# Decoder step with pooling, dilated attention, gates and a squared-ReLU feed-forward

A Trainium2 kernel in Tile, and a series of changes to it. Each change is traced through the code, then its result is given.

The kernel normalizes the tokens, runs a pooling branch and three dilated attention groups, mixes the branches through gates, and applies a squared-ReLU feed-forward whose matmuls use block sums of the weights. Operands are split into high and low parts and multiplied in three passes on TensorE, while VectorE and ScalarE move the results out of PSUM. The feed-forward is a queue of steps: `run` issues loads up to eight steps ahead and weight preparation up to two steps ahead of each step's matmuls and post work. The first five up groups do `p1` and `p2` early in steps 0 to 9, store the results to DRAM, and `back` reloads them for the remaining steps. Rotating tags (`t1`, `t2`, `raw`, `x`), the five weight spots and tracked dependencies order the reuse of memory, and the cache-shift DMAs on the GpSimd queue are paced by entries of `late`.

## The inputs

The reference program's inputs, by name, type and shape:

~~~text
x_prompt: float32 [1, 1024, 1024]
x_sample: float32 [8, 8, 1024]
state_pool: float32 [1, 8, 15, 512]
cache_kv1: float32 [1, 8, 128, 2, 4, 64]
cache_kv2: float32 [1, 8, 512, 2, 4, 64]
cache_kv3: float32 [1, 8, 2048, 2, 4, 64]
ln1: float32 [1, 1024]
w_in: float32 [1, 1024, 4864]
q_norm: float32 [1, 12, 64]
k_norm: float32 [1, 12, 64]
pool_lin: float32 [1, 4, 128, 128]
pool_scale: float32 [1, 512]
w_pa: float32 [1, 512, 1024]
w_pb: float32 [1, 256, 1024]
w_o: float32 [1, 1024, 1024]
ln2: float32 [1, 1024]
w_up: float32 [1, 1024, 4096]
w_down: float32 [1, 4096, 1024]
~~~

## The kernel

This version passes the check below. Parts that the changes do not touch are left out, as marked.

~~~python
from contextlib import ExitStack
import concourse.bass as bass
import concourse.tile as tile
from concourse import mybir
from concourse._compat import with_exitstack
F32 = mybir.dt.float32
F32R = mybir.dt.float32r
AF = mybir.ActivationFunctionType
ALU = mybir.AluOpType
AX = mybir.AxisListType
PSUM = bass.MemoryType.PSUM
DRAM = bass.MemoryType.DRAM
P = 128
D = 1024
SEQ = 1024
NB, NT = 8, 8
TOK = SEQ + NB * NT
KD = D // P
CH = 384
CHUNKS = ((0, 384), (384, 384), (768, 320))
EPS = 1e-6
NEG = -1.0e30
WIN = (128, 512, 2048)
DIL = (1, 4, 16)
HD = 64
KPC = 4
H = TOK // 2
Q = TOK // 4
NG = 16
FIRST = 5
@with_exitstack
def decoder_step(ctx, tc, i, o):
    nc = tc.nc
    v_, s_, g_, t_ = nc.vector, nc.scalar, nc.gpsimd, nc.tensor
    dma = nc.sync.dma_start
    dma_st = nc.sync.dma_start
    def pool(name, bufs=1, **kw):
        return ctx.enter_context(tc.tile_pool(name=name, bufs=bufs, **kw))
    turn = {}
    def rr(p, shape, dt, name, tag, bufs):
        n = turn[p, tag] = turn.get((p, tag), -1) + 1
        return p.tile(shape, dt, name=name, tag=f"{tag}.{n % bufs}", bufs=1)
    cp = pool("const")
    cst = cp.tile([P, i["consts"].shape[1]], F32, name="cst")
    cols = cp.tile([P, i["cols"].shape[1]], F32, name="cols")
    off = [0]
    def take(n):
        r = cst[:, off[0]:off[0] + n]
        off[0] += n
        return r
    ident, m1, m3, halves, hmask, icnt, ms0, ms1, hsel, bsel = (take(n) for n in (128, 256, 128, 64, 1, 15, 136, 136, 4, 4))
    ln1, ln2, pscale, wqc = cols[:, 0:8], cols[:, 8:16], cols[:, 16:20], cols[:, 20:26]
    ones = cp.tile([P, P], F32, name="ones")
    mhalf = cp.tile([P, 8], F32, name="mhalf")
    wqs = cp.tile([P, 6], F32, name="wqs")
    wqk = cp.tile([P, 6], F32, name="wqk")
    xms = cp.tile([P, 9], F32, name="xms")
    rtok = [cp.tile([P, 9], F32, name=f"rtok{g}") for g in range(3)]
    xeps = [cp.tile([P, 9], F32, name=f"xeps{g}") for g in range(3)]
# ... lines 60 to 62 left out
    NS = NT * NB
    acts = ExitStack()
    actp = acts.enter_context(tc.tile_pool(name="act", bufs=1, side="right"))
    act_t = [actp.tile([P, KD, TOK], F32R, name=f"act{hl}") for hl in range(2)]
# ... lines 67 to 69 left out
    def part4(c):
        return slice(CHUNKS[c][0] // 4, (CHUNKS[c][0] + CHUNKS[c][1]) // 4)
    def pieces(c):
        c0, n = CHUNKS[c]
        for q in range(4):
            a, b = max(c0, q * R4), min(c0 + n, (q + 1) * R4)
            if a < b:
                yield slice(a - c0, b - c0), slice(a, b), slice(4 * (a - q * R4) + q, 4 * (b - 1 - q * R4) + q + 1, 4)
    def as4(t):
        return t.rearrange("p (q l) -> p q l", q=4)
    def from4(t, sub="p r l -> p l r"):
        return t.rearrange("p (r l) -> p r l", r=4).rearrange(sub)
    wp = pool("w")
    places = wp.tile([P, 3, 2, 2048], F32R, name="places")
    place = [0]
    throttle = []
    def split(dst_hi, dst_lo, src):
        ins = s_.activation(dst_hi, src, AF.Copy)
        v_.tensor_tensor(dst_lo, src, dst_hi.bitcast(F32), op=ALU.subtract)
        return ins
    def fetch(src, name, a):
        raw = rr(wp, [P, 512], F32, name=f"raw_{name}_{a}", tag="raw", bufs=3)
        dma(raw, src[:, a:a + 512])
        return raw
    coming_up = []
    def ask_ahead():
        for p in coming_up[:3]:
            if p["raw"] is None:
                p["raw"] = fetch(p["src"], p["name"], p["a"])
    def line_up(src, name, *after):
        wt = places[:, place[0] % 3]
        place[0] += 1
        for a, key in zip(range(0, src.shape[1], 512), after):
            coming_up.append(dict(src=src, name=name, a=a, key=key, wt=wt, raw=None))
        ask_ahead()
        return wt
    def feed():
        while coming_up and coming_up[0]["key"] in ends_of:
# ... lines 108 to 111 left out
            if p["a"] + 512 == p["src"].shape[1]:
                throttle.append(ins)
            ask_ahead()
    def panel(src, name, between=None, after=None):
# ... lines 116 to 118 left out
        for a in range(0, n, 512):
# ... lines 120 to 123 left out
            if after is not None:
                behind_pe(ins, after[a // 512])
        throttle.append(ins)
        return wt
    def by_k(wt, kb=KD):
        return wt.rearrange("p s (k n) -> p s k n", k=kb)
    PASSES = ((0, 0), (0, 1), (1, 0))
    last_mm = [None]
    def behind_pe(ins, mm=None):
        tc.add_manual_dep(ins.ins, (mm or last_mm[0]).ins.name,
                          mybir.DependencyInfo(mybir.DependencyClass.Sync, mybir.DependencyReason.DATA), reason="pace")
# ... lines 135 to 144 left out
    o_d = [None] + [dp.tile([P, 4, 2, R4 - 16], F32, name=f"o_d{g}") for g in (1, 2)]
    st_d = [None] + [dp.tile([SEQ, 8], F32, name=f"st_d{g}") for g in (1, 2)]
    amix_d = dp.tile([P, 4, 4, R4], F32, name="amix_d")
    attn_d = dp.tile([P, 2, 4, R4], F32, name="attn_d")
    mix_d = [dp.tile([P, 2, 6, CH], F32, name=f"mix_d{c}") for c in range(3)]
    r_d = dp.tile([TOK], F32, name="r_d")
    h_d = dp.tile([KD, P, TOK], F32, name="h_d")
    u_d = dp.tile([KD, P, H], F32, name="u_d")
    z_d = dp.tile([NG, P, 7, H], F32, name="z_d")
    p_d = dp.tile([FIRST, P, H], F32, name="p_d")
    new_d = dp.tile([NT, NB, 768], F32, name="new_d")
    so_d = [dp.tile([NT, NB, 4, 66], F32, name=f"so_d{g}") for g in range(2)]
    accs = ExitStack()
    acc_p = accs.enter_context(tc.tile_pool(name="acc", bufs=1, space=PSUM))
    spare, held = [0], [0]
    def bank(name):
        held[0] = (held[0] + 1) % 4
        return acc_p.tile([P, 512], F32, name=name, tag=f"acc.{held[0]}", bufs=1)
    def short(name):
        spare[0] = (spare[0] + 1) % 4
        if spare[0] == 4:
            return acc_p.tile([P, 512], F32, name=name, tag="acc.3", bufs=1)
        return ps.tile([P, 512], F32, name=name, tag=f"t.{spare[0]}", bufs=1)
    def short4(name):
        return short(name).rearrange("p (a b) -> p a b", a=4)
    def acc_tile(name, tag="acc", bufs=4):
        return rr(acc_p, [P, 512], F32, name, tag, bufs)
    def spread(dg, r, c, out):
        n = CHUNKS[c][1]
        v_.tensor_tensor(dg, ident.unsqueeze(1).to_broadcast([P, 3, P]),
                         r[:, 3 * c:3 * c + 3].unsqueeze(2).to_broadcast([P, 3, P]), op=ALU.mult)
        t_.matmul(out[:, :n], ones, dg.rearrange("p b t -> p (b t)")[:, :n], start=True, stop=True)
# ... lines 177 to 179 left out
    xp = pa.enter_context(tc.tile_pool(name="pooling", bufs=1, side="right", reuse_waits="tile"))
    ap0 = pb.enter_context(tc.tile_pool(name="att0", bufs=1, reuse_waits="tile"))
    xq = px.enter_context(tc.tile_pool(name="xp", bufs=1, reuse_waits="tile"))
    def win(name):
        return rr(xp, [P, LS], F32, name, "win", 2)
    states = xp.tile([P, 4, 15 * NB], F32, name="states")
    ends = xp.tile([P, 4, 15], F32, name="ends")
    ps = px.enter_context(tc.tile_pool(name="ps_a", bufs=1, space=PSUM))
    rb_s = xp.tile([P, TOK], F32, name="rb_s")
    smp_t = ap0.tile([P, KD, 2 * NS], F32R, name="smp_t", tag="smp")
    def sample_rows():
        for s in range(2):
            for k in range(KD):
                behind_pe(v_.tensor_copy(smp_t[:, k, s * NS:(s + 1) * NS].rearrange("p (l r) -> p l r", r=4),
                                         act4[s][k][:, :, SEQ // 4:].bitcast(F32).rearrange("p r l -> p l r")))
# ... lines 195 to 206 left out
    def square_x(c):
        t = [xs[c, "t", j] for j in range(4)]
        for j in (3, 0, 1, 2):
            behind_pe(s_.activation(t[j], t[j], AF.Square))
        for j in range(3):
            g_.tensor_tensor(t[3], t[3], t[j], op=ALU.add)
    def split_x(c, k):
        c0, n = CHUNKS[c]
        hi, lo = (act4[s][k][:, :, part4(c)] for s in range(2))
        x = xs[c, k].rearrange("p (l r) -> p r l", r=4)
        s_.activation(hi, x, AF.Copy, scale=ln1[:, k:k + 1])
        v_.scalar_tensor_tensor(lo, x, ln1[:, k:k + 1], hi.bitcast(F32), op0=ALU.mult, op1=ALU.subtract)
    def first(j):
        if j:
            load_x(0, j)
        else:
            dma(xs[0, 1], i["xT"][:, 1, :CH])
        split_x(0, 2 * j)
        split_x(0, 2 * j + 1)
    L = 15 + SEQ
    LS = L + NB * 23
# ... lines 228 to 252 left out
    def open_ext(g):
        exts[g] = rr(xp, [P, LS], F32, name=f"ext{g}", tag="ext", bufs=4)
        v_.memset(exts[g][:, :15], 0.0)
# ... lines 256 to 260 left out
    def x_sums(c):
# ... lines 262 to 267 left out
        for b in range(3):
            w = min(P, n - b * P)
            col = slice(3 * c + b, 3 * c + b + 1)
            v_.tensor_scalar(xms[:w, col], rt[b][:w], 1.0 / D, EPS, op0=ALU.mult, op1=ALU.add)
            g_.tensor_tensor(rtok[0][:w, col], xms[:w, col], mhalf[:w, :1], op=ALU.pow)
            v_.tensor_scalar(xeps[0][:w, col], xms[:w, col], EPS, None, op0=ALU.mult)
    def x_spread(c):
        c0, n = CHUNKS[c]
        bc = short(f"bcx{c}")
        spread(win(f"dgs{c}")[:, :3 * P].rearrange("p (b t) -> p b t", b=3), rtok[0], c, bc)
        s_.copy(as4(rb_s)[:, :, part4(c)], bc[:, :n].rearrange("p (l q) -> p q l", q=4))
    def by_residue():
        X = xms[:, :8].unsqueeze(2)
        mvs = win("mv")[:, :3 * P]
        moves = []
        for g, w in ((2, 16), (1, 32)):
            n = P // w
            run = xp.tile([P, w], F32, name=f"run{g}")
            v_.tensor_reduce(run, ident.rearrange("p (m r) -> p m r", r=n), axis=AX.X, op=ALU.add)
            if g == 2:
                to = xp.tile([P, n], F32, name="to2")
# ... lines 289 to 295 left out
        for g, n, mv, to in moves:
# ... lines 297 to 299 left out
            xg = xp.tile([P, 8], F32, name=f"xg{g}")
            v_.tensor_copy(xg.rearrange("p (r h) -> p r h", r=n), mt.rearrange("p (h r) -> p r h", r=n))
            g_.tensor_tensor(rtok[g][:, :8], xg, mhalf, op=ALU.pow)
            v_.tensor_scalar(xeps[g][:, :8], xg, EPS, None, op0=ALU.mult)
    v_.memset(rtok[0], 0.0)
# ... lines 305 to 341 left out
    def soon(*fs):
        if fs:
            later.append(lambda: (fs[0](), soon(*fs[1:])))
    def flush():
        while later:
            later.pop(0)()
    soon(lambda: next(moving, None), lambda: x_spread(0), lambda: x_spread(1), lambda: x_spread(2),
         lambda: dma_st(r_d.unsqueeze(0), rb_s[:1]))
    def pooling(g, res):
# ... lines 351 to 371 left out
        fx = xp.tile([P, 15], F32, name=f"fx{g}", tag="fx")
        behind_pe(v_.tensor_tensor(fx[:, :w - 1], ssum[:, :w - 1], icnt[:, :w - 1], op=ALU.mult))
        v_.tensor_tensor(a[:, :w - 1], fx[:, :w - 1], a[:, :w - 1], op=ALU.subtract)
        v_.scalar_tensor_tensor(a[:, w - 1:], ssum[:, w - 1:], 1.0 / w, a[:, w - 1:], op0=ALU.mult, op1=ALU.subtract)
        v_.scalar_tensor_tensor(smp[:, :, 15:], cur[:, L:].rearrange("p (b t) -> p b t", b=NB)[:, :, 15:], 1.0 / w,
                                smp[:, :, 15:], op0=ALU.mult, op1=ALU.subtract)
        res.append((a, smp[:, :, 15:].rearrange("p b t -> p t b")))
        if g < 3:
# ... lines 380 to 402 left out
    ap1 = pb.enter_context(tc.tile_pool(name="att1", bufs=1, reuse_waits="tile"))
    ap = pb.enter_context(tc.tile_pool(name="att", bufs=1, reuse_waits="tile"))
    ps = pb.enter_context(tc.tile_pool(name="ps_b", bufs=1, space=PSUM, reuse_waits="tile"))
    amp = pam.enter_context(tc.tile_pool(name="amix", bufs=1, reuse_waits="tile"))
    lin = amp.tile([P, 4, P], F32, name="lin")
# ... lines 408 to 411 left out
        def run():
            yield from gen
            done.add(tag)
# ... lines 415 to 420 left out
    def step():
        for f in [later.pop(0) for _ in range(len(later))]:
            f()
        for r in list(active):
            if next(r, True):
                active.remove(r)
        cool[0] -= 1
        for r in waiting[:2]:
            if r not in primed:
                primed.add(r)
                next(r)
        if waiting and cool[0] <= 0:
            r = waiting.pop(0)
            if not next(r, True):
                active.append(r)
            cool[0] = 2
    def qkv_tiles(name, sample):
        qk = rr(ap1, [P, 512], F32, name=f"qk{name}", tag="qk", bufs=2)
        if sample:
            return qk, rr(ap1, [P, 256], F32, name=f"v{name}", tag="vs", bufs=2)
        return qk, rr(ap, [P, 256], F32, name=f"v{name}", tag="v", bufs=4)
    def block_cols(g, blk, s, k):
        if g == 0:
            return nat[s, k]
        if g == 1:
            return act4[s][k][:, blk // 2, blk % 2 * P:(blk % 2 + 1) * P]
        return act4[s][k][:, blk // 2, blk % 2:2 * P:2]
    def res8(blk):
        return blk // 2 + 4 * (blk % 2)
# ... lines 450 to 458 left out
    def qkv_part(g, wts, blk, name, tiles, js, middle=None):
# ... lines 460 to 465 left out
        N = 256 * len(js)
        at = places[:, wts[js[0]]:wts[js[-1]] + 1:max(1, wts[js[-1]] - wts[js[0]])]
        def rhs(s, k):
            return at[:, :, s, k * 256:(k + 1) * 256]
# ... lines 470 to 484 left out
        if js[0] < 2:
            ms = rr(ap1, [P, 8], F32, name=f"ms{name}_{js[0]}", tag="ms", bufs=4)
            r = rr(ap1, [P, 8], F32, name=f"mr{name}_{js[0]}", tag="mr", bufs=4)
            H = 4 * len(js)
# ... lines 489 to 493 left out
            v_.tensor_scalar(ms[:n, :H], ms[:n, :H], 1.0 / HD, xeps[go][:n, col:col + 1], op0=ALU.mult, op1=ALU.add)
            g_.tensor_tensor(r[:n, :H], ms[:n, :H], mhalf[:n, :H], op=ALU.pow)
            def scale():
                for u, j in enumerate(js):
# ... lines 498 to 515 left out
    def attention(g, b, keys, qT, name):
# ... lines 517 to 519 left out
        W = nk * P
# ... lines 521 to 566 left out
    sta = [None] + [ap.tile([P, 8, 8], F32, name=f"sta{g}") for g in (1, 2)]
    pair = {}
    def weights(u):
        nm, den = md[:, 2 * u:2 * u + 2, :, :4], md[:, 2 * u:2 * u + 2, :, 4:]
        mm = ap2.tile([P, 2, 4], F32, name=f"cm{u}", tag="cm2")
        e = ap2.tile([P, 2, 3, 4], F32, name=f"ce{u}", tag="ce2")
        w = ap2.tile([P, 2, 3, 4], F32, name=f"cw{u}", tag="cw2")
        hl = ap2.tile([P, 2, 2, 3, 4], F32R, name=f"hl{u}", tag="hl")
        over = lambda t: t.unsqueeze(2).to_broadcast([P, 2, 3, 4])
        behind_pe(v_.tensor_reduce(mm, nm.rearrange("p b g h -> p b h g"), axis=AX.X, op=ALU.min))
        v_.tensor_tensor(e, over(mm), nm, op=ALU.subtract)
        s_.activation(e, e, AF.Exp)
        v_.tensor_tensor(w, e, den, op=ALU.mult)
        v_.tensor_reduce(mm, w.rearrange("p b g h -> p b h g"), axis=AX.X, op=ALU.add)
        v_.reciprocal(mm, mm)
        v_.tensor_tensor(w, e, over(mm), op=ALU.mult)
        s_.copy(hl[:, :, 0], w)
        v_.tensor_tensor(hl[:, :, 1], w, hl[:, :, 0].bitcast(F32), op=ALU.subtract)
        return hl.rearrange("p b s g h -> p b (s g h)").bitcast(F32)
    def weigh(oc, e):
        for g in range(3):
            v_.tensor_tensor(oc[g], oc[g], e[:, g, :].unsqueeze(2).to_broadcast([P, 4, HD]), op=ALU.mult)
        v_.tensor_tensor(oc[0], oc[0], oc[1], op=ALU.add)
        v_.tensor_tensor(oc[0], oc[0], oc[2], op=ALU.add)
# ... lines 591 to 665 left out
    def sample_own_keys(qs):
        g = 2
        sc = sp1.tile([P, 65, 4], F32, name="sc", tag="sc")
# ... lines 669 to 671 left out
        for j in js:
            t = loaded.pop()
            loaded.append(piece(0, j + KPC, f"k{j + KPC}") if j + KPC < 64 else piece(1, 0, "v0"))
            for n in range(KPC):
                behind_pe(g_.tensor_tensor(t[:, n], t[:, n], qs[:, :256], op=ALU.mult))
            yield
            behind_pe(v_.tensor_reduce(sc[:, j:j + KPC, :].rearrange("p i h -> p (i h)"),
                                       t.rearrange("p i (h d) -> p (i h) d", h=4), axis=AX.X, op=ALU.add))
        st2 = sp1.tile([P, 2, 256], F32, name="ss", tag="ss")
# ... lines 681 to 693 left out
        for j in js:
# ... lines 695 to 697 left out
            for n in range(KPC):
                tv = t[:, n].rearrange("p (h d) -> p h d", h=4)
                behind_pe(g_.tensor_tensor(tv, tv, sc[:, j + n, :].unsqueeze(2).to_broadcast([P, 4, HD]), op=ALU.mult))
            yield
            if j:
# ... lines 703 to 708 left out
    def sample_shared_keys(g, qk, vt):
        R = DIL[g]
        U = NT // R
# ... lines 712 to 750 left out
        qkn = sp.tile([P, 4, 64], F32, name=f"qkn{g}", tag=f"qkn{g}")
# ... lines 752 to 755 left out
        def coming(n):
            for m in range(n, n + deep + 1):
                ask(m)
            prepare(n)
            if deep:
                prepare(n + 1)
        def scores(n):
            bg, _, r = order[n]
            if r == 0:
                ps_[bg] = rest[:, :136] if bg and deep else sp.tile([P, 136], F32, name=f"p{g}{bg}", tag="sp")
# ... lines 766 to 777 left out
        def turned(bg):
# ... lines 779 to 783 left out
            pT = sp.tile([P, 4, R, 32], F32, name=f"pTs{g}{bg}", tag="spT")
# ... lines 785 to 792 left out
        def own_sequence(bg):
            v_.memset(px[bg], 0.0)
            v_.tensor_tensor(px[bg].rearrange("p (t b) -> p t b", t=NT)[:, :, 4 * bg:4 * bg + 4],
                             ps_[bg][:, 128:].unsqueeze(2).to_broadcast([P, NT, 4]),
                             bsel.unsqueeze(1).to_broadcast([P, NT, 4]), op=ALU.mult)
# ... lines 798 to 809 left out
        def out(bg, od):
# ... lines 811 to 813 left out
            def store():
                for _ in range(7 if g and bg else 1):
                    yield
                for b in range(4):
                    behind_pe(dma_st(so_d[g][:, 4 * bg + b], ob[32 * b:32 * b + 32]))
            start(store(), (g, "out", bg), now=True)
            if bg:
                start(sample_back(g), (g, "back"), now=True)
        if deep:
            px = [rest[:, 136:200], rest[:, 200:264]]
            pn = rest[:NS, 264:392]
        for n, (bg, kv, r) in enumerate(order):
            coming(n)
            if r == 0 and kv:
# ... lines 828 to 834 left out
                od = sp.tile([P, 4, HD], F32, name=f"od{g}{bg}", tag="od")
# ... lines 836 to 847 left out
    def sample_back(g):
        for _ in range(8 if g else 2):
            yield
        behind_pe(dma(osm[:64, g], so_d[g].rearrange("t b h c -> (t b) h c")))
    extra = []
    def sample_finish():
# ... lines 854 to 861 left out
        for op in (ALU.min, ALU.add):
# ... lines 863 to 867 left out
            if op == ALU.min:
                v_.tensor_tensor(e, mm.unsqueeze(1).to_broadcast([P, 3, 4]), nm, op=ALU.subtract)
                s_.activation(e, e, AF.Exp)
                v_.tensor_tensor(w, e, den, op=ALU.mult)
# ... lines 872 to 882 left out
        out = ap2.tile([P, 8, NS // 4], F32, name="sat", tag="sat")
# ... lines 884 to 887 left out
    def own_step(every):
        count[0] += 1
        if count[0] % every == 0:
            if next(own_keys, True) is not None and (2, "own") not in done:
                done.add((2, "own"))
# ... lines 893 to 914 left out
    for g in (2, 1, 0):
        nq = i["qk_norm"]
        if g == 1:
# ... lines 918 to 921 left out
            ap2 = pb2.enter_context(tc.tile_pool(name="att2", bufs=1, reuse_waits="tile"))
            sp1 = psm.enter_context(tc.tile_pool(name="smp1", bufs=1, side="right", reuse_waits="tile"))
            np_ = psm2.enter_context(tc.tile_pool(name="nat", bufs=1, side="right", reuse_waits="tile"))
            sp = psm2.enter_context(tc.tile_pool(name="smp2", bufs=1, side="right", reuse_waits="tile"))
            keys = np_.tile([P, 2048], F32, name="keys", tag="nat")
            rest = keys[:, 3 * 4 * 136:]
            extra = [keys[:, n * 4 * 136:(n + 1) * 4 * 136] for n in range(3)]
            osm = ap2.tile([P, 3, 4, 66], F32, name="osm")
            md = ap2.tile([P, 8, 3, 8], F32, name="md")
            wT = ap2.tile([P, 2 * P], F32R, name="wT")
# ... lines 932 to 935 left out
            qs = sp1.tile([P, 768], F32, name="qs")
            for hf in range(2):
                dma(qs[64 * hf:64 * hf + 64], new_d.rearrange("t b c -> (t b) c"))
            wq = sp1.tile([P, 2, 256], F32, name="wq", tag="ss")[:, 0]
# ... lines 940 to 942 left out
        wrow = ap1.tile([P, 256], F32, name=f"wrow{g}", tag="wrow")
# ... lines 944 to 951 left out
        for blks in ((8, 0), (1,), (2,), (3,), (4,), (5,)) + (((6, 7),) if g else ((6,), (7,))):
# ... lines 953 to 959 left out
            for js in (((0, 1), (2,)) if blks[0] in (1, 2, 3, 4, 5) else ((0,), (1,), (2,))):
                for b in blks:
                    own = g < 2 and b < 8 and (g, b, js) not in ((1, 7, (1,)), (1, 6, (2,)), (1, 7, (2,)))
                    def middle():
                        step()
                        if own:
                            own_step(1)
                    if g == 1 and extra and (1, "keys") in done:
                        extra = []
                        natt = np_.tile([P, 8, 2, P], F32R, name="natt", tag="nat")
# ... lines 970 to 977 left out
                    if g == 0 and b == 8 and 2 in js:
                        sel = ap0.tile([P, 1024], F32R, name="sel", tag="smp")[:, :12 * HD]
# ... lines 980 to 987 left out
    while (2, "own") not in done:
        own_step(1)
    assert {(0, "s"), (1, "s"), (0, "keys"), (1, "back")} <= done
    start(sample_finish(), "s", now=True)
    psm2.close()
    psm.close()
    pc = ExitStack()
    gp = pc.enter_context(tc.tile_pool(name="gates", bufs=1, side="right", reuse_waits="tile"))
    rb_g = gp.tile([P, TOK], F32, name="rb_g")
# ... lines 997 to 1016 left out
    def branches():
# ... lines 1018 to 1021 left out
        abp = pc.enter_context(tc.tile_pool(name="ab", bufs=1, reuse_waits="tile"))
        psc = pc.enter_context(tc.tile_pool(name="ps_c", bufs=1, space=PSUM, reuse_waits="tile"))
        ab = abp.tile([P, 2, 6, TOK], F32R, name="ab")
        for c0, n in ((0, 512), (512, 512), (1024, 64)):
            cs = slice(c0, c0 + n)
            for ks in [slice(k, k + 1) for k in range(6)] if n == 512 else [slice(0, 4), slice(4, 6)]:
# ... lines 1028 to 1032 left out
                split(ab[:, 0, ks, cs], ab[:, 1, ks, cs], raw)
    def early(x, d, wt, n):
        ts = []
        for c, m in units[n]:
# ... lines 1037 to 1040 left out
    abp = psc = None
    sga0 = early("a", 0, wga, slice(0, 2))
    wga1 = by_k(panel(i["w_in"][12], "ga1", after=marks[1:2] * 4))
    sga0 += early("a", 0, wga, slice(2, 5))
    wgb = by_k(panel(i["w_in"][15], "gb0", after=marks[4:5] * 4))
    sga0 += early("a", 0, wga, slice(5, 6))
    sga1 = early("a", 1, wga1, slice(0, 6))
    sgb0 = early("b", 0, wgb, slice(0, 3))
    while active or waiting:
        step()
# ... lines 1051 to 1054 left out
    for d in range(4):
# ... lines 1056 to 1062 left out
        for u, (c, m) in enumerate(units):
# ... lines 1064 to 1081 left out
            else:
                last.append((c, m, ga))
                if m == 1:
# ... lines 1085 to 1088 left out
                    for s in range(2):
                        g_.dma_start(act_t[s][:, :6, c0:c0 + n], mix_d[c][:, s, :, :n])
    pc.close()
    accs.close()
    psx = ctx.enter_context(tc.tile_pool(name="ps_x", bufs=1, space=PSUM, reuse_waits="tile"))
    def right(name):
        stack = ExitStack()
        return stack, stack.enter_context(tc.tile_pool(name=name, bufs=1, side="right", reuse_waits="tile"))
    def half(j):
        return slice(j * H, (j + 1) * H)
    def two(t):
        return t.rearrange("p (c n) -> p c n", c=2)
    def by_token(t, j):
        return t.rearrange("p (l q) -> p q l", q=4)[:, 2 * j:2 * j + 2, :]
    def xtile(name):
        return rr(psx, [P, 2, 512], F32, name, "x", 4)
    def xs_of(x):
        return x[:, :, :Q]
    def plane(s, a, j):
        return act_t[s][:, 4 * a:4 * a + 4, half(j)]
# ... lines 1109 to 1112 left out
    fours = [[pool_.tile([P, 4, H], F32, name=f"y{j}_{a}") for a in range(2)] for j, pool_ in enumerate((y0p, y1p))]
    y = [[fours[j][k // 4][:, k % 4] for k in range(KD)] for j in range(2)]
    sqa = [np_p.tile([P, H], F32, name=f"sqa{j}") for j in range(2)]
    hms = np_p.tile([P, 10], F32, name="hms")
    hr = np_p.tile([P, 10], F32, name="hr")
    v_.memset(hr, 0.0)
    rbs = {}
    def norm_sums(j):
# ... lines 1121 to 1124 left out
        for b, w in ((slice(0, 4), P), (slice(4, 5), H % P)):
            col = slice(5 * j + b.start, 5 * j + b.stop)
            v_.tensor_scalar(hms[:w, col], rt[:w, b], 1.0 / D, EPS, op0=ALU.mult, op1=ALU.add)
            g_.tensor_tensor(hr[:w, col], hms[:w, col], mhalf[:w, b], op=ALU.pow)
    def norm_spread(j):
        dg = np_p.tile([P, 5, P], F32, name=f"dg{j}", tag="dg")
# ... lines 1131 to 1136 left out
    def normed(k, j):
        v_.scalar_tensor_tensor(two(y[j][k]), two(y[j][k]), ln2[:, k:k + 1], xs_of(rbs[j]), op0=ALU.mult, op1=ALU.mult)
    def first_half(k):
        split(act[0][k][:, half(0)], act[1][k][:, half(0)], y[0][k])
        dma_st(u_d[k], y[0][k])
# ... lines 1142 to 1174 left out
    up = ups.enter_context(tc.tile_pool(name="up", bufs=1, reuse_waits="tile"))
    up2s = up2 = op = parked = running = None
    spots = places.rearrange("p a s n -> p (a s n)")
    apart = [up.tile([P, 2, 512], F32R, name=f"apart{n}") for n in range(2)]
    up_spots = [spots[:, 8704 + 1024 * n:9728 + 1024 * n].rearrange("p (s n) -> p s n", s=2) for n in range(3)] + apart
    marks_f = []
    spot = [0, 0]
    def raw_tile(name):
        return rr(wq, [P, 2 * (H + 512)], F32, name=f"raw_{name}", tag="raw", bufs=2)
    def sum_tile(name):
        return rr(wp, [P, 512], F32, name=f"sm_{name}", tag="raw", bufs=3)
    def put(t, src, shaped=False):
        view = (lambda a: a.rearrange("p (k n) -> p k n", n=P)) if shaped else (lambda a: a)
        ins = s_.activation(view(t[:, 0]), src, AF.Copy)
        v_.tensor_tensor(view(t[:, 1]), src, view(t[:, 0]).bitcast(F32), op=ALU.subtract)
        marks_f.append(ins)
        return t
    def put_up(src, shaped=False):
        spot[0] += 1
        return put(up_spots[spot[0] % 5], src, shaped)
    def put_down(w, z):
        spot[1] += 1
        at = (8704, 0, 2112, 4224, 6336)[spot[1] % 5]
        return (put(spots[:, at:at + 1024].rearrange("p (s n) -> p s n", s=2), w),
                put(spots[:, at + 1024:at + 2112].rearrange("p (s n) -> p s n", s=2), z))
    def version(hi, lo):
        return lambda s, k, c: (hi, lo)[s][:, k, c * Q:(c + 1) * Q]
    B = {"11": version(plane(0, 0, 0), plane(1, 0, 0)), "21": version(plane(0, 1, 0), plane(1, 1, 0)),
# ... lines 1203 to 1205 left out
    def make_versions():
        nonlocal up2s, up2
        nps.close()
        fours_t = ups.enter_context(tc.tile_pool(name="t4", bufs=1, reuse_waits="tile"))
        sums_at[4] = tuple(fours_t.tile([P, 4, H], F32R, name=f"t4_{s}") for s in range(2))
        res, rep = right("again")
        u12, u22 = fours[1]
        u11 = rep.tile([P, 4, H], F32, name="u11")
        pairs = (slice(0, 2), slice(2, 4))
        def minus(out, a, b):
            for k in pairs:
                v_.tensor_tensor(out[:, k], a[:, k], b[:, k], op=ALU.subtract)
        def parts(hi, lo, f):
            for k in pairs:
                split(hi[:, k], lo[:, k], f[:, k])
# ... lines 1221 to 1240 left out
        y1s.close()
        up2s, up2 = right("up2")
    def products(x, A, Bv, first):
        for c in range(2):
            terms = [(a, b, k) for a, b in PASSES for k in range(4)]
            for n, (a, b, k) in enumerate(terms):
                t_.matmul(x[:, c, :Q], A[:, a, k * P:(k + 1) * P], Bv(b, k, c),
                          start=(first and n == 0), stop=(n == len(terms) - 1), skip_group_check=not first)
    queue, later = [], []
    def step(prep, mm, post, load=None):
        queue.append((load, prep, mm, post))
    def then(f):
        load, prep, mm, post = queue[-1]
        queue[-1] = (load, prep, mm, lambda: (post(), f()))
    def run(ahead=3, load_ahead=9):
        n_load = n_prep = 0
        got = {}
        for n in range(len(queue)):
            while n_load < min(len(queue), n + load_ahead):
                if queue[n_load][0]:
                    queue[n_load][0]()
                n_load += 1
            while n_prep < min(len(queue), n + ahead):
                got[n_prep] = queue[n_prep][1]()
                n_prep += 1
            queue[n][2](got.pop(n))
            queue[n][3]()
            if later:
                later.pop(0)()
    raws, sums, firsts = {}, {}, {}
    def quarter(f, m, a):
        return raws[f][:, :2048].rearrange("p (k n) -> p k n", k=8)[:, 4 * a:4 * a + 4, m * P:(m + 1) * P]
    def load_panel(f):
        raws[f] = raw_tile(f"u{f}")
        for a in range(0, 2048, 512):
            dma(raws[f][:, a:a + 512], i["w_up"][f][:, a:a + 512])
    def load_first(f):
        if f % 2 == 0:
            raws["first", f // 2] = raw_tile(f"uf{f}")
        for a in range(2):
            dma(first_quarter(f, a).rearrange("p (k n) -> p k n", k=4),
                i["w_up"][f].rearrange("p (k n) -> p k n", k=8)[:, 4 * a:4 * a + 4, :P])
    def first_quarter(f, a):
        n = (f % 2 * 2 + a) * 512
        return raws["first", f // 2][:, n:n + 512]
    def temp(n, name):
        return rr(up if n < 3 else up2, [P, H], F32, name=f"t{n}_{name}", tag=f"t{n}", bufs=2 if n < 3 else 1)
    def park(n, name):
        return rr(up, [P, H], F32, name=f"e{n}_{name}", tag=f"e{n}", bufs=1)
    def relu_squared(t):
        s_.activation(t, t, AF.Relu)
        s_.activation(t, t, AF.Square)
    def store_z(f, n, t):
        dma_st(z_d[f, :, n, :], t)
    def group(f, early):
        q = {}
        def xt():
            q["x"] = xtile(f"pz{f}")
            return q["x"]
        def weights(m, a):
            return put_up(first_quarter(f, a)) if early and m == 0 else put_up(quarter(f, m, a), True)
        by_tile = lambda t: t.rearrange("p (k n) -> p k n", n=P)
        def first_post():
            t = (park if early else temp)(1, f)
            firsts[f] = [t, None, q["x"]]
            s_.copy(two(t), xs_of(q["x"]))
            if early:
                dma_st(p_d[f], t)
        def second_post():
            t = (park if early else temp)(2, f)
            s_.activation(two(t), xs_of(firsts[f][2]), AF.Relu)
            s_.activation(t, t, AF.Square)
            store_z(f, 0, t)
            firsts[f][1] = t
        def p1():
            step(lambda: weights(0, 0), lambda A: products(xt(), A, B["11"], True), first_post,
                 (lambda: load_first(f)) if early else (lambda: load_panel(f)))
        def p2():
            step(lambda: weights(0, 1), lambda A: products(firsts[f][2], A, B["21"], False), second_post)
        def back():
            load_panel(f)
            for n, src in ((1, p_d[f]), (2, z_d[f, :, 0, :])):
                firsts[f][n - 1] = temp(n, f"again{f}")
                dma(firsts[f][n - 1], src)
        def summed(n, a, b, op):
            sums[n] = sum_tile(f"{n}_{f}")
            v_.tensor_tensor(by_tile(sums[n]), a, b, op=op)
            return put_up(sums[n])
        def p5():
            def post():
                q["x5"] = q["x"]
                q["s5"] = temp(4, f)
                s_.copy(two(q["s5"]), xs_of(q["x"]))
            step(lambda: summed(1, quarter(f, 1, 0), quarter(f, 1, 1), ALU.add),
                 lambda A: products(xt(), A, B["T1"], True), post, back if early else None)
        def p6():
            def post():
                t = firsts[f][0]
                v_.tensor_tensor(two(t), two(t), xs_of(q["x"]), op=ALU.add)
                q["u2"] = t
            step(lambda: summed(2, by_tile(sums[1]), quarter(f, 0, 0), ALU.subtract),
                 lambda A: products(xt(), A, B["T2"], True), post)
        def p7():
            def post():
                q["x7"] = q["x"]
                u3 = temp(3, f)
                v_.tensor_tensor(two(u3), two(q["u2"]), xs_of(q["x"]), op=ALU.add)
                v_.tensor_tensor(q["s5"], u3, q["s5"], op=ALU.add)
                relu_squared(q["s5"])
                store_z(f, 2, q["s5"])
            step(lambda: summed(3, quarter(f, 0, 0), quarter(f, 1, 0), ALU.subtract),
                 lambda A: products(xt(), A, B["T3"], True), post)
        def p3():
            def post():
                z12 = temp(5, f)
                v_.tensor_tensor(two(z12), two(q["u2"]), xs_of(q["x5"]), op=ALU.add)
                relu_squared(z12)
                t1, t2 = temp(3, f"t1_{f}"), temp(6, f)
                z11, z22 = firsts[f][1], q["s5"]
                v_.tensor_tensor(t1, z12, z11, op=ALU.subtract)
                store_z(f, 3, t1)
                v_.tensor_tensor(t2, z22, t1, op=ALU.subtract)
                store_z(f, 4, t2)
                v_.tensor_tensor(z12, z22, z12, op=ALU.subtract)
                store_z(f, 5, z12)
                q["t2"] = t2
            step(lambda: summed(4, quarter(f, 0, 1), by_tile(sums[2]), ALU.subtract),
                 lambda A: products(q["x5"], A, B["22"], False), post)
        def p4():
            def post():
                z21 = q["u2"]
                v_.tensor_tensor(two(z21), two(z21), xs_of(q["x7"]), op=ALU.add)
                relu_squared(z21)
                store_z(f, 1, z21)
                t4 = temp(7, f)
                v_.tensor_tensor(t4, z21, q["t2"], op=ALU.subtract)
                store_z(f, 6, t4)
            step(lambda: weights(1, 1), lambda A: products(q["x7"], A, B["T4"], False), post)
        return p1, p5, p2, p6, p7, p3, p4
    groups = [group(f, f < FIRST) for f in range(NG)]
    for f in range(FIRST):
        groups[f][0]()
        if f == 0:
            then(lambda: norm_sums(1))
        groups[f][2]()
        if f == 0:
            then(lambda: (norm_spread(1), make_versions()))
    for f in range(NG):
        for n, p in enumerate(groups[f]):
            if f >= FIRST or n not in (0, 2):
                p()
    kept, hs, rows = {}, {}, {}
    def turn_over():
        nonlocal op, parked, running
        ups.close()
        up2s.close()
        acts.close()
        op = ctx.enter_context(tc.tile_pool(name="down", bufs=1, side="right", reuse_waits="tile"))
        parked, running = (op.tile([P, 4, H], F32, name=n) for n in ("parked", "running"))
        for n in (1, 2):
            for f in range(NG):
                kept[n, f] = op.tile([P, 512], F32, name=f"kept{n}_{f}")
    then(turn_over)
    def adds(kt, j, src):
        return lambda: v_.tensor_tensor(hs[kt][:, half(j)], hs[kt][:, half(j)], src, op=ALU.add)
    def row_half(kt, j, src):
        v_.tensor_tensor(by_token(rows[kt], j), two(hs[kt][:, half(j)]), src, op=ALU.add)
    def new_row(kt):
        rows[kt] = op.tile([P, TOK], F32, name=f"row{kt}", tag=f"row.{kt % 4}")
    def row_done(kt):
        dma_st(o["yT"][kt * P:(kt + 1) * P], rows[kt])
    def post_down(p, xs):
        assert not later
        for t in range(4):
            x = xs_of(xs[t])
            v, w = parked[:, t], running[:, t]
            if p in (2, 4):
                kt = t if p == 2 else 4 + t
                v_.tensor_tensor(two(hs[kt][:, half(0)]), two(hs[kt][:, half(0)]), x, op=ALU.add)
            if p == 1:
# ... lines 1421 to 1439 left out
    ZI = {2: 1, 4: 6, 1: 0, 5: 3, 6: 4, 7: 5, 3: 2}
    def down_stage(p):
        q = {}
        def of(f, i_, j_):
            return i["w_down"][f][:, j_ * 1024 + i_ * 512:j_ * 1024 + i_ * 512 + 512]
        def parts(f):
            raw = q[f - f % 2]
            at = f % 2 * (H + 512)
            return raw[:, at:at + 512], raw[:, at + 512:at + 512 + H]
        def load(f):
            if p == 2 and f >= KD:
                kt = f - KD
                hs[kt] = op.tile([P, TOK], F32, name=f"hs{kt}")
# ... lines 1453 to 1456 left out
            if p == 4:
                dma(kept[1, f], of(f, 1, 1))
            elif p == 1:
                dma(kept[2, f], of(f, 0, 0))
            elif p != 6:
                dma(w, of(f, *((1, 0) if p in (5, 7) else (0, 1))))
            dma(z, z_d[f, :, ZI[p], :])
        def prep(f):
            w, z = parts(f)
            if p in (4, 1):
                w = kept[1 if p == 4 else 2, f]
            elif p in (5, 6):
                k1 = kept[1, f]
                if p == 5:
                    v_.tensor_tensor(k1, w, k1, op=ALU.add)
                else:
                    v_.tensor_tensor(k1, k1, kept[2, f], op=ALU.subtract)
                w = k1
            elif p == 7:
                v_.tensor_tensor(w, kept[2, f], w, op=ALU.subtract)
            elif p == 3:
                v_.tensor_tensor(w, w, kept[1, f], op=ALU.subtract)
            return put_down(w, z)
        def mm(f, AZ):
            A, Z = AZ
            if f == 0:
                q["x"] = [xtile(f"pd{p}_{t}") for t in range(4)]
            for t in range(4):
                for c in range(2):
                    for n, (a, b) in enumerate(PASSES):
                        t_.matmul(q["x"][t][:, c, :Q], A[:, a, t * P:(t + 1) * P], Z[:, b, c * Q:(c + 1) * Q],
                                  start=(f == 0 and n == 0), stop=(f == NG - 1 and n == 2))
        for f in range(NG):
            step(lambda f=f: prep(f), lambda AZ, f=f: mm(f, AZ),
                 (lambda: post_down(p, q["x"])) if f == NG - 1 else (lambda: None), lambda f=f: load(f))
    for p in (2, 4, 1, 5, 6, 7, 3):
        down_stage(p)
    run()
    shifts = []
    for g, n_rows in ((2, 60), (1, 63), (0, 60)):
        src, dst = i[f"cache_kv{g + 1}"], o[f"kv{g + 1}_sample"]
        for w in range(0, WIN[g] - NT, n_rows):
            cut = lambda t, a: t[a:a + n_rows].rearrange("w b c -> w (b c)").rearrange("w (x c) -> (w x) c", x=2)
            shifts.append((cut(dst, w), cut(src, w + NT)))
    n_up = 7 * NG
    late = [t for t in throttle[13:-8] for _ in range(4)] + [t for t in throttle[-8:] for _ in range(2)]
    late += marks_f[:n_up] + marks_f[n_up + 24:-20:2]
    for n, (d, a) in enumerate(shifts):
        ins = g_.dma_start(d, a)
        tc.add_manual_dep(ins.ins, late[n * len(late) // len(shifts)].ins.name,
                          mybir.DependencyInfo(mybir.DependencyClass.Sync, mybir.DependencyReason.DATA), reason="pace")
def _constants(np):
    q, k = np.arange(128)[:, None], np.arange(128)[None, :]
    z = lambda ok: np.where(ok, 0.0, NEG)
    parts = [
        np.eye(128),
        z(k >= q), z(k <= q),
        z((k <= q) & ((q - k) % 2 == 0)),
        (q % 64 == k[:, :64]) * 1.0,
        z(q < 64),
        np.broadcast_to(1.0 / np.arange(1, 16), (128, 15)),
    ]
    t, h, j = (q // 4) % 8, q % 4, np.arange(136)[None, :]
    for r in (1, 4):
        new = j - 128
        ok = np.where(j < 128, j * r + t % r >= t, (new <= t) & ((t - new) % r == 0))
        parts.append(z(ok))
    parts += [
        (np.arange(4)[None, :] == h) * 1.0,
        (np.arange(4)[None, :] == q // 32) * 1.0,
    ]
    return np.ascontiguousarray(np.concatenate(parts, axis=1).astype(np.float32))
_OUTS = {
    "yT": (1024, 1088), "pool_prompt": (4, 128, 15), "pool_sample": (4, 128, 8, 15),
    "kv1_prompt": (128, 512), "kv2_prompt": (512, 512), "kv3_prompt": (1024, 512),
    "kv1_sample": (128, 8, 512), "kv2_sample": (512, 8, 512), "kv3_sample": (2048, 8, 512),
}
def _layout(np, inp):
    inp = {k: np.asarray(v) for k, v in inp.items()}
    c = np.ascontiguousarray
    def panels(w, kb, n):
        return c(w.reshape(kb, 128, -1, n).transpose(2, 1, 0, 3).reshape(-1, 128, kb * n))
    x = np.concatenate([inp["x_prompt"].reshape(1024, 1024), inp["x_sample"].transpose(1, 0, 2).reshape(64, 1024)])
    a = {
        "consts": _constants(np),
        "cols": c(np.concatenate([inp["ln1"].reshape(8, 128).T, inp["ln2"].reshape(8, 128).T,
                                  inp["pool_scale"].reshape(4, 128).T, inp["q_norm"].reshape(6, 128).T], axis=1)),
        "qk_norm": c(np.stack([inp["q_norm"].reshape(3, 256), inp["k_norm"].reshape(3, 256)], axis=1)),
        "xT": c(x.reshape(1088, 8, 128).transpose(2, 1, 0)),
        "w_in": panels(inp["w_in"][0], 8, 256),
        "w_ab": c(np.concatenate([panels(inp["w_pa"][0], 4, 256), panels(inp["w_pb"][0], 2, 256)], axis=2)),
# ... lines 1548 to 1573 left out
def kernel(**inputs):
# ... lines 1575 to 1582 left out
    for name, a in data.items():
        arrays[f"in_{name}_dram"] = a
        ins[name] = nc.dram_tensor(f"in_{name}_dram", a.shape, _mybir.dt.from_np(a.dtype), kind="ExternalInput").ap()
    for name, shape in _OUTS.items():
        outs[name] = nc.dram_tensor(f"out_{name}_dram", shape, F32, kind="ExternalOutput").ap()
# ... lines 1588 to 1592 left out
~~~

## The check

Each version is built for the chip and then run in the instruction-level simulator with its race detector on. The run must end, and the outputs must be finite and agree with the reference within bounds. A version can fail by a data race (a PSUM bank conflict among them), a semaphore race, a deadlock, NaN or inf, wrong values, a read of memory that it has not written, or a refusal by the build. The simulator fills memory that was never written with NaN and refuses most reads of bytes that still belong to an earlier tile. Tile gives a tile its slot at its first write; tiles of one tag take their slots in the order in which the code first writes them, while other ready work may be reordered; a deadlock over slots is found when the kernel is built.

## Change 1, to the kernel above

~~~diff
--- before.py
+++ after.py
@@ -1284,9 +1284,7 @@
         n = (f % 2 * 2 + a) * 512
         return raws["first", f // 2][:, n:n + 512]
     def temp(n, name):
-        return rr(up if n < 3 else up2, [P, H], F32, name=f"t{n}_{name}", tag=f"t{n}", bufs=2 if n < 3 else 1)
-    def park(n, name):
-        return rr(up, [P, H], F32, name=f"e{n}_{name}", tag=f"e{n}", bufs=1)
+        return rr(up if n < 3 else up2, [P, H], F32, name=f"t{n}_{name}", tag=f"t{n}", bufs=3 if n < 3 else 1)
     def relu_squared(t):
         s_.activation(t, t, AF.Relu)
         s_.activation(t, t, AF.Square)
@@ -1301,13 +1299,13 @@
             return put_up(first_quarter(f, a)) if early and m == 0 else put_up(quarter(f, m, a), True)
         by_tile = lambda t: t.rearrange("p (k n) -> p k n", n=P)
         def first_post():
-            t = (park if early else temp)(1, f)
+            t = temp(1, f)
             firsts[f] = [t, None, q["x"]]
             s_.copy(two(t), xs_of(q["x"]))
             if early:
                 dma_st(p_d[f], t)
         def second_post():
-            t = (park if early else temp)(2, f)
+            t = temp(2, f)
             s_.activation(two(t), xs_of(firsts[f][2]), AF.Relu)
             s_.activation(t, t, AF.Square)
             store_z(f, 0, t)
@@ -1498,9 +1496,7 @@
         for w in range(0, WIN[g] - NT, n_rows):
             cut = lambda t, a: t[a:a + n_rows].rearrange("w b c -> w (b c)").rearrange("w (x c) -> (w x) c", x=2)
             shifts.append((cut(dst, w), cut(src, w + NT)))
-    n_up = 7 * NG
-    late = [t for t in throttle[13:-8] for _ in range(4)] + [t for t in throttle[-8:] for _ in range(2)]
-    late += marks_f[:n_up] + marks_f[n_up + 24:-20:2]
+    late = throttle[13:] + marks_f[:-20]
     for n, (d, a) in enumerate(shifts):
         ins = g_.dma_start(d, a)
         tc.add_manual_dep(ins.ins, late[n * len(late) // len(shifts)].ins.name,
~~~

The change drops `park`, gives early groups' `first_post` and `second_post` tiles from `temp` with three slots for `t1` and `t2`, and rebuilds `late` from `throttle[13:]` and `marks_f[:-20]`. Two things are to be checked: whether every shift DMA's `late` instruction can complete without that DMA, and whether each `t1` and `t2` slot is released before its next tile's first write without waiting on that write.

`put` appends one mark per call: 16 groups of seven `put_up` calls give 112, and seven down stages of 16 `put_down` calls, two `put` calls in each, give 224. The shifts are traced after `run()`, only other shifts follow them, and `tc.add_manual_dep` makes the shift wait for its entry. No entry waits on a shift.

Steps 0 to 9 are the early `p1` and `p2`; group 0 continues at step 10. With `load_ahead=9`, its `back` is traced at n = 2, before group 1's `first_post`. Tag `t1` is thus written as `t1_0`, `t1_again0`, `t1_1`, `t1_2`, `t1_3`, and three slots put `t1_3` on `t1.1` behind `t1_again0`. In `t2.1` the successor is `t2_again1`, which group 0 never reads.

`t1_again0` is `q["u2"]`, read by `p7` at step 12. Step 12's weights (`spot[0]` 13) overwrite the spot of step 7 (`spot[0]` 8). Step 7, group 3's `p2`, accumulates in PSUM only after `first_post` has copied it into `t1_3`. So `t1_3` waits for step 12, step 12 for step 7, step 7 for `t1_3`.

Verdict: it deadlocks.

Result: the version deadlocked.

~~~text
DeadlockException: Deadlock detected!
Tile t2_again1_9071 (needed by I-9072, InstDMACopy from kernel.py::1322) is waiting for a slot of tag 't2.1' of pool 'up' (bufs=1); all of that tag's slots are held by t2_again0_8912.
Tile t1_3_9061 (needed by I-9062, InstTensorCopy from kernel.py::1304) is waiting for a slot of tag 't1.1' of pool 'up' (bufs=1); all of that tag's slots are held by t1_again0_8910.
Tile raw_u2_9228 (needed by I-9229, InstDMACopy from kernel.py::1276) is waiting for a slot of tag 'raw.1' of pool 'wq' (bufs=1); all of that tag's slots are held by raw_u0_8905.
Tile raw_u3_9406 (needed by I-9407, InstDMACopy from kernel.py::1276) is waiting for a slot of tag 'raw.0' of pool 'wq' (bufs=1); all of that tag's slots are held by raw_u1_9064.
[cut]
~~~

## Change 2, to the kernel above

~~~diff
--- before.py
+++ after.py
@@ -1332,7 +1332,7 @@
                 q["s5"] = temp(4, f)
                 s_.copy(two(q["s5"]), xs_of(q["x"]))
             step(lambda: summed(1, quarter(f, 1, 0), quarter(f, 1, 1), ALU.add),
-                 lambda A: products(xt(), A, B["T1"], True), post, back if early else None)
+                 lambda A: products(xt(), A, B["T1"], True), post, (lambda: load_panel(f)) if early else None)
         def p6():
             def post():
                 t = firsts[f][0]
@@ -1345,7 +1345,7 @@
                 q["x7"] = q["x"]
                 u3 = temp(3, f)
                 v_.tensor_tensor(two(u3), two(q["u2"]), xs_of(q["x"]), op=ALU.add)
-                v_.tensor_tensor(q["s5"], u3, q["s5"], op=ALU.add)
+                g_.tensor_tensor(q["s5"], u3, q["s5"], op=ALU.add)
                 relu_squared(q["s5"])
                 store_z(f, 2, q["s5"])
             step(lambda: summed(3, quarter(f, 0, 0), quarter(f, 1, 0), ALU.subtract),
@@ -1357,7 +1357,7 @@
                 relu_squared(z12)
                 t1, t2 = temp(3, f"t1_{f}"), temp(6, f)
                 z11, z22 = firsts[f][1], q["s5"]
-                v_.tensor_tensor(t1, z12, z11, op=ALU.subtract)
+                g_.tensor_tensor(t1, z12, z11, op=ALU.subtract)
                 store_z(f, 3, t1)
                 v_.tensor_tensor(t2, z22, t1, op=ALU.subtract)
                 store_z(f, 4, t2)
@@ -1498,9 +1498,7 @@
         for w in range(0, WIN[g] - NT, n_rows):
             cut = lambda t, a: t[a:a + n_rows].rearrange("w b c -> w (b c)").rearrange("w (x c) -> (w x) c", x=2)
             shifts.append((cut(dst, w), cut(src, w + NT)))
-    n_up = 7 * NG
-    late = [t for t in throttle[13:-8] for _ in range(4)] + [t for t in throttle[-8:] for _ in range(2)]
-    late += marks_f[:n_up] + marks_f[n_up + 24:-20:2]
+    late = throttle[13:] + marks_f[:-20]
     for n, (d, a) in enumerate(shifts):
         ins = g_.dma_start(d, a)
         tc.add_manual_dep(ins.ins, late[n * len(late) // len(shifts)].ins.name,
~~~

The change makes the early `p5` load only its panel instead of calling `back`, moves the `s5` and `t1` operations to GpSimd, and rebuilds `late`. Two things are to be checked: whether each early group's `e1` and `e2` tiles can be released before the next group's `park` tiles are first written, and whether the operands of the two moved operations all lie in SBUF.

`park` gives `e1` and `e2` one slot each. Without `back`, `firsts[f]` keeps the parked tiles, so `e1_0` becomes group 0's `q["u2"]`. Steps 0 to 9 are the early `p1` and `p2`; group 0's `p5`, `p6`, `p7`, `p3` and `p4` are steps 10 to 14. `p3` reads `e1_0` together with `q["x5"]`, the product of `p5`.

Step 10's weights (`spot[0]` 11) overwrite the spot of step 5 (`spot[0]` 6), modulo 5. Step 5 is group 2's `p2`; it accumulates in `firsts[2][2]` only after `first_post` has copied that tile into `e1_2`, which follows `e1_1` in `e1.0`. So `e1_1` waits for `e1_0`, `e1_0` for step 13, step 13 for step 10, step 10 for step 5, and step 5 for `e1_1`. `e2_0`, read as `z11`, is overheld too, but `second_post` of group 1 comes a step after its `first_post`.

`u3`, `q["s5"]`, `t1` and `z12` come from `up2` and `z11` from `up`, both SBUF; the PSUM reads stay on `v_` and `s_`. That place holds, and the build stops at `e1.0`.

Verdict: it deadlocks.

Result: the version deadlocked.

~~~text
DeadlockException: Deadlock detected!
Tile raw_u1_9060 (needed by I-9061, InstDMACopy from kernel.py::1276) is waiting for a slot of tag 'raw.0' of pool 'wq' (bufs=1); all of that tag's slots are held by raw_uf4_8764.
Tile e1_1_8937 (needed by I-8938, InstTensorCopy from kernel.py::1306) is waiting for a slot of tag 'e1.0' of pool 'up' (bufs=1); all of that tag's slots are held by e1_0_8798.
Tile raw_u2_9220 (needed by I-9221, InstDMACopy from kernel.py::1276) is waiting for a slot of tag 'raw.1' of pool 'wq' (bufs=1); all of that tag's slots are held by raw_u0_8905.
Tile sm_4_0_9190 (needed by I-9191, InstTensorTensor from kernel.py::1327) is waiting for a slot of tag 'raw.2' of pool 'w' (bufs=1); all of that tag's slots are held by sm_1_0_9095.
[cut]
~~~

## Change 3, to the kernel above

~~~diff
--- before.py
+++ after.py
@@ -1498,9 +1498,7 @@
         for w in range(0, WIN[g] - NT, n_rows):
             cut = lambda t, a: t[a:a + n_rows].rearrange("w b c -> w (b c)").rearrange("w (x c) -> (w x) c", x=2)
             shifts.append((cut(dst, w), cut(src, w + NT)))
-    n_up = 7 * NG
-    late = [t for t in throttle[13:-8] for _ in range(4)] + [t for t in throttle[-8:] for _ in range(2)]
-    late += marks_f[:n_up] + marks_f[n_up + 24:-20:2]
+    late = throttle[13:] + marks_f[:-20]
     for n, (d, a) in enumerate(shifts):
         ins = g_.dma_start(d, a)
         tc.add_manual_dep(ins.ins, late[n * len(late) // len(shifts)].ins.name,
~~~

The change rebuilds `late`, the list of instructions that pace the cache-shift DMAs, as `throttle[13:]` followed by `marks_f[:-20]`, without the earlier repeats and strides. Two things are to be checked: whether each instruction picked from `late` can complete without waiting on the shift DMA tied to it, and whether the shift DMAs' source and destination rows are free of conflicting accesses at the new times.

`put` appends one mark per call: 112 from `put_up` and 224 from `put_down`, so `marks_f[:-20]` keeps 316. The loops make 34 + 8 + 2 = 44 shifts, and `n * len(late) // len(shifts)` stays below `len(late)`. `tc.add_manual_dep` makes each shift the successor of its entry. The shifts are traced after `run()`, with only other shifts behind them, and they move `i` to `o` without holding a tile, so no slot release depends on one. On the GpSimd queue a shift becomes ready only after its entry, hence after all work that the entry needs. No entry can wait on its shift.

The row counts divide exactly: 34 × 60 = 2040, 8 × 63 = 504 and 2 × 60 = 120, each `WIN[g] - NT`. Destination slices of one output are therefore disjoint and end before its last eight rows. Sources start at `w + NT` in `cache_kv`, an `ExternalInput` separate from the output, so one shift never reads what another writes. The diff leaves `cut` and the bounds alone, and tracked accesses stay ordered apart from the pacing edge.

Verdict: it passes the check.

Result: the version passed the check.

## Change 4, on top of change 3

~~~diff
--- before.py
+++ after.py
@@ -1307,7 +1307,7 @@
             if early:
                 dma_st(p_d[f], t)
         def second_post():
-            t = (park if early else temp)(2, f)
+            t = temp(2, f)
             s_.activation(two(t), xs_of(firsts[f][2]), AF.Relu)
             s_.activation(t, t, AF.Square)
             store_z(f, 0, t)
~~~

The change makes `second_post` take its tile from `temp` for early groups too, so they share the two `t2` slots with the tiles that `back` reloads. Two things are to be checked: whether `z_d[f, :, 0, :]` is stored before `back` reads it, and whether each `t2` slot's tile can have its last read before the next tile in that slot must be written.

`second_post` of group f runs at step 2f + 1 and ends in `store_z(f, 0, t)`. `back` is the load of step 10 + 5f, which `load_ahead=9` traces at n = 2 + 5f. For all five early groups the store is traced first on the same `z_d` rows, so the tracked read-after-write dependency orders the reload behind it.

Tag `t2` is now written in the order `t2_0`, `t2_again0`, `t2_1`, `t2_2`. With two slots, `t2_2` falls on `t2.1`, held by `t2_again0`. That tile is group 0's `z11`, last read at step 13 by `v_.tensor_tensor(t1, z12, z11, op=ALU.subtract)`. `z12` is built from `q["u2"]`, which `p6` completes at step 11.

`xtile` rotates over four PSUM slots. The calls run: `p1` of groups 2, 3 and 4, then group 0's `p5` and `p6`, so `p6` needs the slot of `pz2`. `pz2` is freed only after group 2's `second_post` reads it, in the very activation that first writes `t2_2`. So `t2_2` waits for step 13, step 13 for step 11, step 11 for `pz2`, and `pz2` for `t2_2`.

Verdict: it deadlocks.

Result: the version deadlocked.

~~~text
DeadlockException: Deadlock detected!
Tile t1_again2_9233 (needed by I-9234, InstDMACopy from kernel.py::1324) is waiting for a slot of tag 't1.0' of pool 'up' (bufs=1); all of that tag's slots are held by t1_again0_8910.
Tile t2_2_9030 (needed by I-9031, InstActivation from kernel.py::1311) is waiting for a slot of tag 't2.1' of pool 'up' (bufs=1); all of that tag's slots are held by t2_again0_8912.
Tile t1_again3_9411 (needed by I-9412, InstDMACopy from kernel.py::1324) is waiting for a slot of tag 't1.1' of pool 'up' (bufs=1); all of that tag's slots are held by t1_again1_9069.
Tile raw_u3_9406 (needed by I-9407, InstDMACopy from kernel.py::1276) is waiting for a slot of tag 'raw.0' of pool 'wq' (bufs=1); all of that tag's slots are held by raw_u1_9064.
[cut]
~~~

## Change 5, on top of change 3

~~~diff
--- before.py
+++ after.py
@@ -1301,13 +1301,13 @@
             return put_up(first_quarter(f, a)) if early and m == 0 else put_up(quarter(f, m, a), True)
         by_tile = lambda t: t.rearrange("p (k n) -> p k n", n=P)
         def first_post():
-            t = (park if early else temp)(1, f)
+            t = temp(1, f)
             firsts[f] = [t, None, q["x"]]
             s_.copy(two(t), xs_of(q["x"]))
             if early:
                 dma_st(p_d[f], t)
         def second_post():
-            t = (park if early else temp)(2, f)
+            t = temp(2, f)
             s_.activation(two(t), xs_of(firsts[f][2]), AF.Relu)
             s_.activation(t, t, AF.Square)
             store_z(f, 0, t)
~~~

The change makes `first_post` and `second_post` take their tiles from `temp` in all groups, so early results and `back`'s reloads share two slots each of `t1` and `t2`. Two things are to be checked: whether every `t1` and `t2` slot can be released without depending on the tile next due in it, and whether `p_d` and `z_d` hold the early results when `back` reads them.

With `load_ahead=9`, group 0's `back`, the load of step 10, is traced at n = 2, before group 1's `first_post` in the same pass. Tag `t1` is written as `t1_0`, `t1_again0`, `t1_1`, `t1_2`, and two slots put `t1_2` on `t1.1` behind `t1_again0`. That tile is `q["u2"]`: `p3` at step 13 reads it together with `q["x5"]`, and `p4` at step 14 uses it last.

`q["x5"]` is the product of `p5` at step 10. Its weights (`spot[0]` 11) overwrite the spot of step 5 (`spot[0]` 6), modulo 5. Step 5, group 2's `p2`, accumulates in `firsts[2][2]` only after `first_post` at step 4 has copied that tile into `t1_2`. So `t1_2` waits for step 13, step 13 for step 10, step 10 for step 5, and step 5 for `t1_2`. `t2_2` is likewise due behind `t2_again0`, but its write at step 5 comes after this stop.

`p_d` and `z_d` are stored at steps 2f and 2f + 1, while `back` is traced at n = 2 + 5f. The reloads follow the stores, so the DRAM contents are right and the deadlock comes from the circle above.

Verdict: it deadlocks.

Result: the version deadlocked.

~~~text
DeadlockException: Deadlock detected!
Tile t1_2_9001 (needed by I-9002, InstTensorCopy from kernel.py::1306) is waiting for a slot of tag 't1.1' of pool 'up' (bufs=1); all of that tag's slots are held by t1_again0_8910.
Tile raw_u2_9228 (needed by I-9229, InstDMACopy from kernel.py::1276) is waiting for a slot of tag 'raw.1' of pool 'wq' (bufs=1); all of that tag's slots are held by raw_u0_8905.
Tile raw_u3_9406 (needed by I-9407, InstDMACopy from kernel.py::1276) is waiting for a slot of tag 'raw.0' of pool 'wq' (bufs=1); all of that tag's slots are held by raw_u1_9064.
Tile sm_1_1_9270 (needed by I-9271, InstTensorTensor from kernel.py::1327) is waiting for a slot of tag 'raw.0' of pool 'w' (bufs=1); all of that tag's slots are held by sm_2_0_9135.
[cut]
~~~

## Change 6, to the kernel above

~~~diff
--- before.py
+++ after.py
@@ -1345,7 +1345,7 @@
                 q["x7"] = q["x"]
                 u3 = temp(3, f)
                 v_.tensor_tensor(two(u3), two(q["u2"]), xs_of(q["x"]), op=ALU.add)
-                v_.tensor_tensor(q["s5"], u3, q["s5"], op=ALU.add)
+                g_.tensor_tensor(q["s5"], u3, q["s5"], op=ALU.add)
                 relu_squared(q["s5"])
                 store_z(f, 2, q["s5"])
             step(lambda: summed(3, quarter(f, 0, 0), quarter(f, 1, 0), ALU.subtract),
@@ -1357,7 +1357,7 @@
                 relu_squared(z12)
                 t1, t2 = temp(3, f"t1_{f}"), temp(6, f)
                 z11, z22 = firsts[f][1], q["s5"]
-                v_.tensor_tensor(t1, z12, z11, op=ALU.subtract)
+                g_.tensor_tensor(t1, z12, z11, op=ALU.subtract)
                 store_z(f, 3, t1)
                 v_.tensor_tensor(t2, z22, t1, op=ALU.subtract)
                 store_z(f, 4, t2)
~~~

The change moves two elementwise operations, the sum into `q["s5"]` in `p7` and the difference into `t1` in `p3`, from the Vector engine to GpSimd. Two things are to be checked: whether all operands of the two operations are SBUF tiles that GpSimd can reach, and whether GpSimd can issue them without waiting behind a paced shift DMA that itself depends on their results.

`u3` and `t1` come from `temp(3, ...)`, `q["s5"]` from `temp(4, f)` and `z12` from `temp(5, f)`, all in `up2`; `z11` is a `t2` tile of `up`. Both pools are opened without `space=PSUM`, and each tile is `[P, H]` in F32. The adds that take `xs_of(q["x"])` and `xs_of(q["x5"])` stay on `v_`. The Trainium skill's "GPSIMD Engine Reference" gives that engine no PSUM access, and neither moved line needs any. The sum is in place element by element, so each core touches only its own partitions. `t1` reuses the `t3` slot of `u3` once the sum has read it, and the sum does not need `t1`.

The shifts are traced after `run()`, behind both moved lines, and neither line reads or writes a cache row. `tc.add_manual_dep` makes a shift ready only after its entry of `late`, hence after every instruction that the entry depends on. Where such an entry needs a moved result, the GpSimd operation is already placed ahead of the shift on that queue. No circle forms, and semaphores order the ScalarE, VectorE and DMA readers behind GpSimd.

Verdict: it passes the check.

Result: the version passed the check.

## Change 7, on top of change 3

~~~diff
--- before.py
+++ after.py
@@ -1361,7 +1361,7 @@
                 store_z(f, 3, t1)
                 v_.tensor_tensor(t2, z22, t1, op=ALU.subtract)
                 store_z(f, 4, t2)
-                v_.tensor_tensor(z12, z22, z12, op=ALU.subtract)
+                g_.tensor_tensor(z12, z22, z12, op=ALU.subtract)
                 store_z(f, 5, z12)
                 q["t2"] = t2
             step(lambda: summed(4, quarter(f, 0, 1), by_tile(sums[2]), ALU.subtract),
@@ -1373,7 +1373,7 @@
                 relu_squared(z21)
                 store_z(f, 1, z21)
                 t4 = temp(7, f)
-                v_.tensor_tensor(t4, z21, q["t2"], op=ALU.subtract)
+                g_.tensor_tensor(t4, z21, q["t2"], op=ALU.subtract)
                 store_z(f, 6, t4)
             step(lambda: weights(1, 1), lambda A: products(q["x7"], A, B["T4"], False), post)
         return p1, p5, p2, p6, p7, p3, p4
~~~

The change moves the in-place difference into `z12` in `p3` and the difference into `t4` in `p4` from the Vector engine to GpSimd. Two things are to be checked: whether the overwrite of `z12` is ordered after the read of it for `t1` and before `store_z(f, 5, z12)`, and whether `z21` and `q["t2"]` are complete SBUF tiles, still held, when GpSimd reads them.

`relu_squared(z12)` finishes `z12` on ScalarE, then `v_.tensor_tensor(t1, z12, z11, op=ALU.subtract)` reads it. The moved line is traced after both and rewrites `z12`, so the read is a tracked write-after-read and now gets a wait between VectorE and GpSimd. `store_z(f, 5, z12)` is traced next and reads the new value, a read-after-write. The subtraction takes and returns the same element, so each core stays in its own partitions. `z12` has the single `t5` slot, freed only after that store.

`z21` is `q["u2"]`, a `t1` tile of `up`: VectorE adds PSUM into it, `relu_squared(z21)` completes it, and the moved line follows. `q["t2"]` is the single `t6` tile, written by VectorE in `p3` of the same group. The next `t6` writer is the following group's `p3`, which waits for release, while this group's `p4` needs nothing from it. `t4` and both inputs are SBUF tiles. The shifts, traced last and ready only after their entries of `late`, cannot stand ahead of GpSimd work those entries need, so both operations complete with the right values.

Verdict: it passes the check.

Result: the version passed the check.
